# A change to a kernel

A Trainium2 kernel in raw Bass. Each change is traced through the code before it is run; then its result is given, and at the end why.

## The inputs

From the reference program:

~~~python
D_MODEL = 1024
BATCH = 1
SEQ = 2048
DEPTH = 1
DEC_BATCH = 8
DEC_SEQ = 1
PAST_LEN = 4096
PAGE_SIZE = 128
GLA_HEADS = 4
GLA_DV = D_MODEL // 2 // GLA_HEADS
GLA_DK = GLA_DV // 2
GLA_WIDTH = GLA_HEADS * GLA_DV
GLA_KWIDTH = GLA_HEADS * GLA_DK
GLA_RANK = 16
GLA_TAU = 16.0
GLA_CHUNK = 64
SWA_HEADS = 8
SWA_HD = 64
SWA_KV_HEADS = 2
SWA_GROUP = SWA_HEADS // SWA_KV_HEADS
SWA_WIDTH = SWA_HEADS * SWA_HD
SWA_KVWIDTH = SWA_KV_HEADS * SWA_HD
WINDOW = 128
MIX_WIDTH = GLA_WIDTH + SWA_WIDTH
EPS = 1e-6
NEG_INF = -1e30
SPLITS = (GLA_KWIDTH, GLA_KWIDTH, GLA_WIDTH, GLA_WIDTH, GLA_RANK,
          SWA_WIDTH, SWA_KVWIDTH, SWA_KVWIDTH, SWA_WIDTH)
IN_WIDTH = sum(SPLITS)
SPLIT_POINTS = [int(o) for o in np.cumsum(SPLITS)[:-1]]
kernel_name = "hymba_gla_swa_sink_step"
_drawn_inputs = setup_inputs
def setup_inputs(seed: int = 0) -> dict:
    key = jax.random.key(seed)
    ks = jax.random.split(key, 16)
    w_buf = min(WINDOW, PAST_LEN)
    f32 = jnp.float32
    return {
        "x_prompt": jax.random.normal(ks[0], (BATCH, SEQ, D_MODEL), f32),
        "x_sample": jax.random.normal(ks[1], (DEC_BATCH, DEC_SEQ, D_MODEL), f32),
        "state_gla": 0.5 * jax.random.normal(ks[2], (DEPTH, DEC_BATCH, GLA_HEADS, GLA_DK, GLA_DV), f32),
        "cache_win_k": jax.random.normal(ks[3], (DEPTH, DEC_BATCH, w_buf, SWA_KV_HEADS, SWA_HD), f32),
        "cache_win_v": jax.random.normal(ks[4], (DEPTH, DEC_BATCH, w_buf, SWA_KV_HEADS, SWA_HD), f32),
        "norm_in": 1.0 + 0.01 * jax.random.normal(ks[5], (DEPTH, D_MODEL), f32),
        "w_in": jax.random.normal(ks[6], (DEPTH, D_MODEL, IN_WIDTH), f32) * D_MODEL ** -0.5,
        "w_gate_up": jax.random.normal(ks[7], (DEPTH, GLA_RANK, GLA_KWIDTH), f32) * GLA_RANK ** -0.5,
        "b_gate": 0.1 * jax.random.normal(ks[8], (DEPTH, GLA_KWIDTH), f32),
        "gla_norm": 1.0 + 0.01 * jax.random.normal(ks[9], (DEPTH, GLA_DV), f32),
        "attn_sinks": 0.5 * jax.random.normal(ks[10], (DEPTH, SWA_HEADS), f32),
        "w_out": jax.random.normal(ks[11], (DEPTH, MIX_WIDTH, D_MODEL), f32) * MIX_WIDTH ** -0.5,
        "norm_f": 1.0 + 0.01 * jax.random.normal(ks[12], (D_MODEL,), f32),
    }
def setup_inputs(seed=0):
    import zlib
    import numpy as np
    out = dict(_drawn_inputs(seed))
    spreads = {}
    factors = {'norm_in': 3.645, 'gla_norm': 40.334, 'attn_sinks': 64.0, 'norm_f': 33.31}
    for name, (base, spread) in spreads.items():
        noise = np.random.default_rng([zlib.crc32(name.encode()), seed]).standard_normal(out[name].shape)
        drawn = base * np.exp(spread * noise) if base else spread * noise
        out[name] = __import__('jax').numpy.asarray(drawn.astype(out[name].dtype))
    for name, factor in factors.items():
        out[name] = (out[name] * factor).astype(out[name].dtype)
    return out
~~~

## The kernel

This version passes the check below. Parts that the changes do not touch are left out, as marked.

~~~python
from contextlib import ExitStack
import concourse.bass as bass
from concourse import mybir
F32 = mybir.dt.float32
F16 = mybir.dt.float16
BF16 = mybir.dt.bfloat16
I32 = mybir.dt.int32
ALU = mybir.AluOpType
ACT = mybir.ActivationFunctionType
AX = mybir.AxisListType
P = 128
D = 1024
DT = D // P
SEQ = 2048
NT = SEQ // P
NS = 8
EPS = 1e-6
TAU = 16.0
HG, DK, DV = 4, 64, 128
FT = HG * DK // P
KVH, GRP, HD = 2, 4, 64
RANK = 16
GROUPS = [("gqk", 512), ("sq", 512), ("sklow", 272), ("gv", 512), ("gg", 512), ("sg", 512)]
COL = {}
# ... lines 25 to 47 left out
class Tile:
    def __init__(self, off, j=None):
        self.off, self.j = off, j
        self.p = off % 2
    @property
    def n(self):
        return self.off if self.j is None else self.j * 2 + self.off
    def __add__(self, d):
        return Tile(self.off + d, self.j)
    @property
    def static(self):
        return self.j is None
    @property
    def tokens(self):
        return NS if self.static and self.off == NT else P
    @property
    def sample(self):
        return self.static and self.off == NT
class Events:
    def __init__(self, sem, names):
        self.sem, self.names = sem, names
    def at(self, name, t):
        return t.n * len(self.names) + (self.names.index(name) + 1)
    def wait(self, eng, name, t):
# ... lines 72 to 82 stand in the diff
    def _in_head(self, t):
        return t.static and t.off < 2
    def bank(self, name, t):
        if self._in_head(t):
            return self.banks[self.head.index((name, t.off)) % 2]
        return self.banks[(len(self.order) * t.p + self._index(name, t)) % 2]
    def wait_full(self, eng, name, t):
        if self._in_head(t):
            eng.wait_ge(self.full, self.head.index((name, t.off)) + 1)
        else:
            eng.wait_ge(self.full, t.n * len(self.order) + (self._index(name, t) + 1))
    def wait_freed(self, eng, name, t):
        who = dict(self._list(t))[name]
        if self._in_head(t):
            before = self.head[:self.head.index((name, t.off)) + 1]
            eng.wait_ge(self.freed[who], sum(1 for u, _ in before if dict(self.order)[u] == who))
            return
        total = sum(1 for _, w in self.order if w == who)
        rank = [u for u, w in self._list(t) if w == who].index(name) + 1
        eng.wait_ge(self.freed[who], t.n * total + rank)
    def wait_free(self, eng, name, t):
# ... lines 104 to 112 left out
        else:
            self.wait_freed(eng, self.order[len(self.order) + i - 2][0], t + -1)
# ... lines 115 to 119 left out
def hymba_step_kernel(nc, xT_d, xq_d, xsT_d, xs_d, w_d, gin_d, gout_d, wgu_d, bg_d, sink_d, normf_d, normfT_d,
                      state_d, kcT_d, vc_d, sinks_s_d, ident_d, tri_d, lvl_d, leafscan_d, band_d, older_d, window_d,
                      y_d, ys_d, Sp_d, kp_d, vp_d, Ss_d, ksT_d, vs_d):
    with ExitStack() as ctx:
        def sb(name, shape, dt=F32):
            return ctx.enter_context(nc.sbuf_tensor(name, shape, dt))
        def sem(name):
            return ctx.enter_context(nc.semaphore(name))
# ... lines 128 to 136 left out
        gq = sb("gla_q", [P, 2, FT, P])
        gk = sb("gla_k", [P, 2, FT, P])
        gv = sb("gla_v", [P, 2, HG * DV])
# ... lines 140 to 145 left out
        glow = sb("g_low", [P, 2, RANK])
        S_bd = sb("gla_state", [P, FT, 2, DV])
        normf = sb("norm_f", [P, D])
        normfT = sb("norm_f_T", [P, DT])
        flex = sb("flex", [P, 8192])
        stage = [flex[:, 4096 * s:4096 * s + 4096] for s in range(2)]
        stage += [w[:, :, :].rearrange("p d c -> p (d c)").bitcast(F32) for w in (wo_hi, wo_lo)]
        at = [0]
        def part(n):
            at[0] += n
            return flex[:, at[0] - n:at[0]]
        xres = part(D)
        QE = part(4 * FT * P).rearrange("p (l f h c) -> p l f h c", l=4, f=FT, h=2)
        gates = part(D)
        PT = part(2 * 2 * 2 * P).bitcast(F16).rearrange("p (s m l h c) -> p s m l h c", s=2, m=2, l=2, h=2)
        KST = part(HG * DK)
        at[0] = 4096
        EX = part(8 * FT * P).rearrange("p (s f c) -> p s f c", s=8, f=FT)
        PR = part(2 * 2 * P).rearrange("p (s h c) -> p s h c", s=2, h=2)
        QL = part(FT * P).rearrange("p (f c) -> p f c", f=FT)
        AT = part(HG * P).rearrange("p (h c) -> p h c", h=HG)
        bsum = part(FT * P).rearrange("p (f c) -> p f c", f=FT)
        assert at[0] <= 8192
        lsum = sb("decay_sum_leaf", [P, FT, P])
        ogT_hi = sb("ogT_hi", [P, DT, P], F16)
        ogT_lo = sb("ogT_lo", [P, DT, P], F16)
        junk = sb("junk", [P, D], BF16)
        glT = sb("g_lowT", [RANK, P])
        ident = sb("ident", [P, P])
# ... lines 175 to 179 left out
        lvlmask = sb("level_mask", [P, 4, DK])
# ... lines 181 to 184 left out
        wgu = sb("w_gate_up", [RANK, HG * DK])
        bg = sb("b_gate", [P, FT])
# ... lines 187 to 202 left out
        banks = [ctx.enter_context(nc.psum_tensor(f"bank{i}", [P, 512], F32)) for i in range(8)]
        accS, accG = banks[6], banks[7]
# ... lines 205 to 223 left out
        pj = Ring(banks[0:2], sem("proj_full"), {"act": sem("proj_freed_act"), "dve": sem("proj_freed_dve")},
                  [("bc", "dve"), ("gqk", "act"), ("sq", "act"), ("sklow", "dve"), ("gv", "dve"),
                   ("gg", "act"), ("sg", "act")],
                  [("bc", "dve"), ("gqk", "act"), ("sq", "act"), ("sklow", "dve"), ("gv", "dve"), ("low", "act"),
# ... lines 228 to 230 left out
                  [("bc", 0), ("sklow", 0), ("bc", 1), ("gqk", 0), ("sklow", 1), ("gqk", 1), ("sq", 0), ("sq", 1),
                   ("gv", 0), ("gv", 1), ("gg", 0), ("sg", 0), ("gg", 1), ("sg", 1)])
        at_ring = Ring(banks[2:4], sem("attn_full"), {"act": sem("attn_freed_act"), "dve": sem("attn_freed_dve")},
                       [("s0", "dve"), ("s1", "dve"), ("s2", "dve"), ("s3", "dve"),
# ... lines 235 to 242 stand in the diff
        dve_g = Events(sem("dve_gla"), ["mz", "la", "lc", "scan", "D", "leaf", "Q", "QF", "L16"])
        pool_g = Events(sem("pool_gla"), ["leaf", "D"])
        pool_w = Events(sem("pool_win"), ["gs"])
# ... lines 246 to 254 left out
        dve_o = Events(sem("dve_out"), ["sg", "amw", "oms", "on0", "on1", "orstd", "gg", "am", "amc", "rsc", "gsc0",
# ... lines 256 to 299 left out
        def head(u, i):
# ... lines 301 to 324 left out
        def _(sp):
# ... lines 326 to 366 left out
            def body(t):
                n = t.tokens
                if not (t.static and t.off == 0):
                    sp.wait_ge(y_out, t.n * 16)
                sp.dma_start(xres, xq_d[bass.ds(t.n, 1)].rearrange("a p c -> (a p) c")).then_inc(xres_in, 16)
                if not (t.static and t.off + 2 > NT):
                    load_x(t + 2)
                dve_o.wait(sp, "y", t)
                sp.dma_start(y_d[bass.ds(t.n, 1)].rearrange("a p c -> (a p) c"), xres).then_inc(y_out, 16)
# ... lines 376 to 405 left out
            sp.wait_ge(y_out, 16 * NT)
            sp.wait_ge(tail_out, 16 * (HG + KVH + 1 + 3 + 1))
        @block.tensor
        def _(pe):
            def split_product(out, terms, start=True, stop=True):
                last = len(terms) - 1
                for i, (a_hi, a_lo, b_hi, b_lo) in enumerate(terms):
                    nc.tensor.matmul(out, a_hi, b_hi, start=start and i == 0, stop=False)
                    nc.tensor.matmul(out, a_hi, b_lo, start=False, stop=False)
                    mm = nc.tensor.matmul(out, a_lo, b_hi, start=False, stop=stop and i == last)
                return mm
            def bc(t):
# ... lines 418 to 420 left out
                nc.tensor.matmul(pj.bank("bc", t)[:, 0:n], ones[0:n, :].broadcast_to([n, P]), diag[0:n, 0:n],
                                 start=True, stop=True).then_inc(pj.full, 1)
            def features(t, bank, at_, c0, ntile, step=P):
                n = t.tokens
                for f in range(ntile):
                    c = c0 + f * P
                    mm = split_product(bank[:, at_ + f * step:at_ + f * step + n],
# ... lines 428 to 436 left out
            def proj_rest(t, name, d0, d1=DT):
                mm = rows(t, pj.bank(name, t), 0, COL[name], 512, d0, d1)
                if d1 == DT:
                    mm.then_inc(pj.full, 1)
# ... lines 441 to 444 left out
            def proj(t, name, d1=DT, halfway=None):
# ... lines 446 to 452 left out
                if name in ("gqk", "sq"):
                    mm = features(t, bank, 0, COL[name], 2)
                    if halfway is not None:
                        bound(halfway)
                    mm = features(t, bank, 2 * P, COL[name] + 2 * P, 2)
                elif name == "gates":
                    mm = features(t, bank, 0, COL["gg"], DT, step=NS)
                elif name == "sklow":
                    features(t, bank, 0, COL[name], 1)
                    mm = rows(t, bank, P, COL[name] + P, P + RANK)
                elif halfway is not None:
                    rows(t, bank, 0, COL[name], 512, 0, DT // 2)
                    bound(halfway)
                    mm = rows(t, bank, 0, COL[name], 512, DT // 2, DT)
                else:
                    mm = rows(t, bank, 0, COL[name], 512, 0, d1)
                if d1 == DT:
                    mm.then_inc(pj.full, 1)
            def scores(t, pair):
# ... lines 472 to 474 left out
                if pair == 0:
                    pj.wait_freed(pe, "sq", t)
                    pj.wait_freed(pe, "sklow", t)
                    if not (t.static and t.off == 0):
                        win_kept.wait(pe, "win", t + -1)
                for i in range(2):
                    for h, name in enumerate(units):
                        r = h * HD
                        mm = nc.tensor.matmul(at_ring.bank(name, t)[:, i * 2 * P:(i + 1) * 2 * P],
                                              sq[r:r + HD, t.p, 2 * pair + i, :], kwin[r:r + HD, t.p, :],
                                              start=True, stop=True)
                        if i == 1:
                            mm.then_inc(at_ring.full, 1)
            def turn_probs(t, u):
# ... lines 489 to 491 left out
                bank = tr.bank(name, t)
                for i in range(2):
# ... lines 494 to 501 stand in the diff
                h = u % 2
                for i in range(2):
                    c = (u // 2 * 2 + i) * P + h * HD
                    v = v16[:, t.p, :, h * HD:h * HD + HD]
                    mm = split_product(accS[:, c:c + HD],
                                       [(PT[:, u % 2, m, 0, i, :], PT[:, u % 2, m, 1, i, :], v[:, 2 * m], v[:, 2 * m + 1])
                                        for m in range(2)])
# ... lines 509 to 516 stand in the diff
                bank = tr.bank("z", t)
                for f in range(FT):
# ... lines 519 to 524 stand in the diff
                dve_g.wait(pe, "leaf", t)
                for f in range(FT):
                    for h in range(2):
                        r = h * DK
                        mm = nc.tensor.matmul(at_ring.bank(f"leaf{h}", t)[:, f * P:f * P + P],
                                              EX[r:r + DK, S_LEAFK, f, :], QL[r:r + DK, f, :], start=True, stop=True)
                        if f == FT - 1:
                            mm.then_inc(at_ring.full, 1)
            def level_scores(t, name, l0):
                at_ring.wait_free(pe, name, t)
                dve_g.wait(pe, "QF", t)
                bank = at_ring.bank(name, t)
                for l in range(2):
                    for f in range(FT):
                        c = (l * FT + f) * P
                        mm = nc.tensor.matmul(bank[:, c:c + P], EX[:, l0 + l, f, :],
                                              QE[:, l0 + l, f].rearrange("p h c -> p (h c)"), start=True, stop=True)
                mm.then_inc(at_ring.full, 1)
            def turn_keys(t):
                tr.wait_free(pe, "KST", t)
                dve_g.wait(pe, "QF", t)
                for f in range(FT):
                    tp = nc.tensor.transpose(tr.bank("KST", t)[:, f * P:f * P + P], EX[:, S_STATE, f, :], ident[:, :])
                tp.then_inc(tr.full, 1)
            def gla_out(t):
                if not (t.static and t.off == 0):
                    dve_o.wait(pe, "gg", t + -1)
                    tr.wait_freed(pe, "SU", t + -1)
# ... lines 553 to 558 left out
                for h in range(HG):
                    mm = nc.tensor.matmul(accG[:, h * DV:h * DV + DV], AT[:, h, :],
                                          gv[:, t.p, h * DV:h * DV + DV], start=False, stop=h == HG - 1,
                                          skip_group_check=True)
                mm.then_inc(pe_o.sem, 1)
            def state_update(t):
                tr.wait_free(pe, "SU", t)
                tr.wait_freed(pe, "KST", t)
                bank = tr.bank("SU", t)
                for h in range(HG):
                    r, f = DK * (h % 2), h // 2
                    mm = nc.tensor.matmul(bank[r:r + DK, f * DV:f * DV + DV], KST[:, h * DK:h * DK + DK],
                                          gv[:, t.p, h * DV:h * DV + DV], start=True, stop=True)
                mm.then_inc(tr.full, 1)
            def turn_out(t, g):
# ... lines 574 to 576 left out
                dve_o.wait(pe, f"gsc{g}", t)
# ... lines 578 to 581 left out
                tp.then_inc(tr.full, 1)
            def out_proj(t, g):
# ... lines 584 to 586 left out
                if g == 0:
                    tr.wait_freed(pe, "og1", t)
# ... lines 589 to 592 left out
                split_product(at_ring.bank(name, t)[0:n, :],
                              [(ogT_hi[:, f, 0:n], ogT_lo[:, f, 0:n], wo_hi[:, f, c:c + 512], wo_lo[:, f, c:c + 512])
                               for f in range(DT)]).then_inc(at_ring.full, 1)
# ... lines 596 to 599 left out
            def s_turn_low():
                bank = s_begin("low")
                pj.wait_freed(pe, "sklow", S)
                nc.tensor.transpose(bank[0:RANK, 0:NS], glow[0:NS, S.p, :], ident[0:NS, 0:NS]).then_inc(pj.full, 1)
            def s_gate_up():
                bank = s_begin("z")
                pj.wait_freed(pe, "low", S)
                for f in range(FT):
                    mm = nc.tensor.matmul(bank[:, f * NS:f * NS + NS], wgu[:, f * P:f * P + P], glT[:, 0:NS],
                                          start=True, stop=True)
                mm.then_inc(pj.full, 1)
            def s_turn_keys():
# ... lines 612 to 614 left out
                tp.then_inc(pj.full, 1)
            def s_scores(i):
                bank = s_begin(f"sc{i}")
                after(pe, "dve_qs")
                for b in range(4):
                    mm = nc.tensor.matmul(bank[0:8, b * P:b * P + P], s_qs[:, 4 * i + b, :], s_kT[:, 4 * i + b, :],
                                          start=True, stop=True)
                mm.then_inc(pj.full, 1)
            def s_outer(r):
                bank = s_begin(f"kv{r}")
                after(pe, "dve_km")
                for b in range(2):
                    for h in range(HG):
                        c, o = (2 * b + h // 2) * DV, DK * (h % 2)
                        mm = nc.tensor.matmul(bank[o:o + DK, c:c + DV], s_km[:, 2 * r + b, h * DK:h * DK + DK],
                                              gv[0:NS, S.p, h * DV:h * DV + DV], start=True, stop=True)
                mm.then_inc(pj.full, 1)
            def s_turn_probs():
# ... lines 633 to 636 left out
                tp.then_inc(pj.full, 1)
            def s_values():
# ... lines 639 to 641 left out
                for b in range(NS):
                    mm = nc.tensor.matmul(bank[:, 8 * b:8 * b + 8], s_v[:, b, :], s_pT[:, b, :], start=True, stop=True)
                mm.then_inc(pj.full, 1)
            def s_gla_out():
# ... lines 646 to 648 left out
                for b in range(NS):
                    for f in range(FT):
                        c = b * HG + f * 2
                        mm = nc.tensor.matmul(bank[:, c:c + 2], s_state[:, b, f, :], s_q2[:, f, b, :],
                                              start=True, stop=True)
                mm.then_inc(pj.full, 1)
            def s_sum(name, step, src):
                bank = s_begin(name)
                after(pe, step)
                nc.tensor.matmul(bank[:, 0:src.shape[1]], ones[:, :].broadcast_to([P, P]), src, start=True, stop=True
                                 ).then_inc(pj.full, 1)
            def s_out_proj():
                bank = s_begin("y")
                after(pe, "dve_lo")
                for k in range(DT):
                    c = k * P
                    mm = split_product(bank[:, k * NS:k * NS + NS],
                                       [(wo_hi[:, f, c:c + P], wo_lo[:, f, c:c + P], s_ogh[:, f, :], s_ogl[:, f, :])
                                        for f in range(DT)])
                mm.then_inc(pj.full, 1)
# ... lines 669 to 672 left out
            proj(Tile(0), "sklow")
# ... lines 674 to 676 left out
            proj(Tile(1), "sklow")
            proj(Tile(1), "gqk")
            proj(Tile(0), "sq", halfway=4)
# ... lines 680 to 700 stand in the diff
                turn_probs(t, 1)
                scores(t, 1)
                if not early:
                    proj(nxt, "sklow")
                values(t, 0)
                values(t, 1)
                turn_probs(t, 2)
                turn_probs(t, 3)
                if early:
                    proj(nxt, "gg", 3)
                leaf_scores(t)
                if early:
                    proj_rest(nxt, "gg", 3, 6)
                else:
                    proj(nxt, "gv")
                values(t, 2)
                level_scores(t, "L1", 0)
# ... lines 718 to 727 stand in the diff
                    proj_rest(nxt, "gg", 3)
                proj(nxt, "sg", 5)
                turn_out(t, 0)
                turn_out(t, 1)
                proj_rest(nxt, "sg", 5)
                out_proj(t, 0)
                if not (t.static and t.off + 2 > NT):
                    bc(t + 2)
# ... lines 736 to 744 stand in the diff
            turn_probs(t, 0)
            turn_probs(t, 1)
            scores(t, 1)
# ... lines 748 to 781 left out
        def _(act):
# ... lines 783 to 792 left out
            def split_u(t):
                n = t.tokens
                pj.wait_freed(act, "bc", t)
                if not (t.static and t.off < 2):
                    pj.wait_full(act, "sg", t + -2)
                nc.scalar.copy(u_hi[:, t.p, :, 0:n], xT[:, :, 0:n]).then_inc(act_u.sem, 1)
            def take_qk(t):
# ... lines 800 to 803 left out
                nc.scalar.activation(gk[:, t.p, :, 0:n], bank[:, 2:4, 0:n], ACT.Identity,
                                     scale=inv[:, 0:1]).then_inc(pj.freed["act"], 1)
            def take_sq(t):
# ... lines 807 to 809 left out
                nc.scalar.activation(sq[:, t.p, :, 0:n], bank[:, :, 0:n], ACT.Identity,
                                     scale=invq[:, 1:2]).then_inc(pj.freed["act"], 1)
            def take_gate(t, g):
                n, name = t.tokens, ("gg", "sg")[g]
                pj.wait_full(act, name, t)
                if g == 0 and not (t.static and t.off == 0):
                    tr.wait_full(act, "og1", t + -1)
                nc.scalar.activation(gates[0:n, g * 512:g * 512 + 512], pj.bank(name, t)[0:n, :], ACT.Silu,
                                     scale=inv[0:n, 4 + g:5 + g]).then_inc(pj.freed["act"], 1)
# ... lines 819 to 826 stand in the diff
                act_g.wait(act, "ez", t)
                nc.scalar.activation(EX[:, 1], EX[:, 1], ACT.Ln, bias=1.0).then_inc(act_g.sem, 1)
            def decays(t):
                dve_g.wait(act, "scan", t)
                nc.scalar.activation(EX[:, S_INTER], bsum[:, :, :], ACT.Exp, scale=1 / TAU)
                nc.scalar.activation(dec[:, :].unsqueeze(2), bsum[:, :, P - 1:P], ACT.Exp, scale=1 / TAU)
                pool_g.wait(act, "leaf", t)
                nc.scalar.activation(EX[:, S_LEAFK], EX[:, S_LEAFQ], ACT.Exp, scale=-1 / TAU)
                nc.scalar.activation(EX[:, S_LEAFQ], EX[:, S_LEAFQ], ACT.Exp, scale=1 / TAU).then_inc(act_g.sem, 1)
                pool_g.wait(act, "D", t)
                dve_g.wait(act, "D", t)
                nc.scalar.activation(EX[:, 0:5], EX[:, 0:5], ACT.Exp, scale=1 / TAU).then_inc(act_g.sem, 1)
            def probs(t, u):
                at_ring.wait_freed(act, f"s{u}", t)
                for i in range(2):
                    k = head(u, i)
# ... lines 843 to 856 left out
            def take_kst(t):
                tr.wait_full(act, "KST", t)
                nc.scalar.copy(KST[:, :], tr.bank("KST", t)[:, 0:2 * P]).then_inc(tr.freed["act"], 1)
            def head_norm(t):
# ... lines 861 to 866 left out
                dve_o.wait(act, "oms", t)
# ... lines 868 to 870 left out
            def take_out(t, g):
# ... lines 872 to 874 left out
                nc.scalar.copy(ogT_hi[:, 4 * g:4 * g + 4, 0:n], bank[:, :, 0:n]).then_inc(act_o.sem, 1)
            def final_norm(t):
# ... lines 877 to 880 left out
                dve_o.wait(act, "hms", t)
# ... lines 882 to 908 left out
            def s_low():
                pj.wait_full(act, "low", S)
                nc.scalar.copy(glT[:, 0:NS], pj.bank("low", S)[0:RANK, 0:NS]).then_inc(pj.freed["act"], 1)
            def s_take_gates():
# ... lines 913 to 915 left out
                nc.scalar.activation(s_gates[:, 4:8], bank[:, 4:8], ACT.Silu, scale=inv[:, 5:6]
                                     ).then_inc(pj.freed["act"], 1)
# ... lines 918 to 938 left out
            for dst, src in ((ident[:, :], ident_d), (gin[:, :], gin_d)):
# ... lines 940 to 945 left out
            sum_w(1)
            for i in range(NG):
# ... lines 948 to 954 stand in the diff
                if i + 2 < NG:
                    sum_w(i + 2)
# ... lines 957 to 963 left out
                if i == 4:
                    take_sq(Tile(0))
# ... lines 966 to 975 stand in the diff
                    act.wait_ge(w_lo_done, NG)
                    act.wait_ge(w_lo_pool, NG)
                    probs_hi(t, 0)
                    probs_hi(t, 1)
                    take_gate(t, 0)
                    take_gate(t, 1)
                    nc.scalar.preload_act_table_set(LOG_EXP_SET)
                else:
# ... lines 984 to 999 stand in the diff
                    norm_rows(t + 2)
# ... lines 1001 to 1020 stand in the diff
            probs_hi(t, 2)
            probs_hi(t, 3)
# ... lines 1023 to 1035 left out
        def _(dve):
# ... lines 1037 to 1046 left out
            def mean_square(t):
                s = xst[0:t.tokens, t.p]
                act_u.wait(dve, "ssq", t)
                V.tensor_scalar(s[:, 1:2], s[:, 0:1], 1.0 / D, EPS, ALU.mult, ALU.add).then_inc(dve_u.sem, 1)
            def norm_x(t):
# ... lines 1052 to 1056 left out
                V.tensor_scalar(diag[0:n, 0:n], ident[0:n, 0:n], s[:, 5:6], None, ALU.mult).then_inc(dve_u.sem, 1)
            def scale_u(t):
# ... lines 1059 to 1061 left out
                V.tensor_tensor(xT[:, :, 0:n], xT[:, :, 0:n], bcast(pj.bank("bc", t)[:, 0:n], 1, DT),
                                ALU.mult).then_inc(pj.freed["dve"], 1)
# ... lines 1064 to 1068 left out
            def take_kv(t):
                n = t.tokens
                pj.wait_full(dve, "sklow", t)
# ... lines 1072 to 1078 left out
                V.tensor_scalar(glow[0:n, t.p, :], bank[0:n, 2 * P:2 * P + RANK], inv[0:n, 2:3], None,
                                ALU.mult).then_inc(pj.freed["dve"], 1)
            def split_v(t):
                v = v16[:, t.p]
                pj.wait_freed(dve, "sklow", t)
                V.tensor_copy(v[:, 0], vf[:, t.p])
                V.tensor_tensor(vdiff[:, :], vf[:, 1 - t.p], vf[:, t.p], ALU.subtract).then_inc(dve_v.sem, 1)
                dve_v.wait(dve, "vd", t)
                V.tensor_tensor(v[:, 1], vf[:, t.p], v[:, 0], ALU.subtract)
                V.tensor_copy(v[:, 2], vdiff[:, :]).then_inc(dve_v.sem, 1)
                dve_v.wait(dve, "vh", t)
                V.tensor_tensor(v[:, 3], vdiff[:, :], v[:, 2], ALU.subtract).then_inc(dve_v.sem, 1)
            def take_gv(t):
                n = t.tokens
                pj.wait_full(dve, "gv", t)
                V.tensor_scalar(gv[0:n, t.p, :], pj.bank("gv", t)[0:n, :], inv[0:n, 3:4], None,
                                ALU.mult).then_inc(pj.freed["dve"], 1)
            def take_z(t):
                tr.wait_full(dve, "z", t)
                bank = tr.bank("z", t)
                for f in range(FT):
# ... lines 1100 to 1105 stand in the diff
                dve_g.wait(dve, "mz", t)
                V.tensor_tensor(EX[:, 2], EX[:, 2], EX[:, 1], ALU.subtract).then_inc(dve_g.sem, 1)
                dve_g.wait(dve, "la", t)
                V.tensor_scalar(EX[:, 3], EX[:, 2], LEAF_FLOOR * TAU, None, ALU.max).then_inc(dve_g.sem, 1)
                dve_g.wait(dve, "lc", t)
                for f in range(FT):
                    V.tensor_tensor_scan(bsum[:, f, :], leafscan[:, 0, :], EX[:, 2, f, :], 0.0, ALU.mult, ALU.add)
                    sc = V.tensor_tensor_scan(lsum[:, f, :], leafscan[:, 1, :], EX[:, 3, f, :], 0.0, ALU.mult, ALU.add)
                sc.then_inc(dve_g.sem, 1)
                dve_g.wait(dve, "scan", t)
                for l in range(DVE_LEVELS):
                    level_differences(V, l)
                V.tensor_tensor(EX[:, S_STATE], bsum[:, :, P - 1:P].broadcast_to([P, FT, P]), bsum[:, :, :],
                                ALU.subtract).then_inc(dve_g.sem, 1)
            def factors(t):
                act_g.wait(dve, "leaf", t)
                V.tensor_tensor(QL, gq[:, t.p], EX[:, S_LEAFQ], ALU.mult)
                V.tensor_tensor(EX[:, S_LEAFK], EX[:, S_LEAFK], gk[:, t.p], ALU.mult).then_inc(dve_g.sem, 1)
                act_g.wait(dve, "E", t)
                for l, s in enumerate(LEVELS):
                    for h in range(2):
                        r = h * DK
                        late = lambda ap: ap.rearrange("p f (b c) -> p f b c", c=2 * s)[:, :, :, s:2 * s]
                        V.tensor_tensor(QE[r:r + DK, l, :, h, :].rearrange("p f (b c) -> p f b c", c=s),
                                        late(gq[r:r + DK, t.p]), late(EX[r:r + DK, l]), ALU.mult)
                V.tensor_tensor(EX[:, S_INTER], EX[:, S_INTER], gq[:, t.p], ALU.mult).then_inc(dve_g.sem, 1)
                dve_g.wait(dve, "Q", t)
                V.tensor_tensor(EX[:, 0:5], EX[:, 0:5], bcast(gk[:, t.p], 1, 5), ALU.mult).then_inc(dve_g.sem, 1)
            def assemble_leaves(t):
                for h in range(2):
                    at_ring.wait_full(dve, f"leaf{h}", t)
                    V.tensor_tensor(heads_of(h), at_ring.bank(f"leaf{h}", t)[:, 0:FT * P].rearrange(
                        "p (f c) -> p f c", f=FT), bcast(leafmask[:, :], 1, FT), ALU.mult
                                    ).then_inc(at_ring.freed["dve"], 1)
            def assemble_levels(t):
# ... lines 1141 to 1145 left out
                V.tensor_copy(AT[64:96, :, 96:128], lv[64:96, 1, :, 32:64]).then_inc(at_ring.freed["dve"], 1)
# ... lines 1147 to 1151 left out
                masked_copy(t, 2).then_inc(dve_g.sem, 1)
                dve_g.wait(dve, "L16", t)
                V.tensor_copy(kwin[HD:P, 1 - t.p, 0:P], kwin[HD:P, t.p, P:2 * P]).then_inc(win_kept.sem, 1)
                masked_copy(t, 3).then_inc(at_ring.freed["dve"], 1)
# ... lines 1156 to 1164 left out
            def update_state(t):
                tr.wait_full(dve, "SU", t)
# ... lines 1167 to 1172 left out
                up.then_inc(tr.freed["dve"], 1)
            def row_max(t, u):
# ... lines 1175 to 1190 left out
                m.then_inc(at_ring.freed["dve"], 1)
            def take_pt(t, u):
                act_p.wait(dve, f"h{u}", t)
                V.scalar_tensor_tensor(out=PT[:, u % 2, 0, 1], in0=tr.bank(f"pt{u}", t)[:, 0:2 * P].rearrange(
                    "p (h c) -> p h c", h=2), scalar=P_TOP, in1=PT[:, u % 2, 0, 0], op0=ALU.mult, op1=ALU.subtract
                                       ).then_inc(tr.freed["dve"], 1)
# ... lines 1197 to 1220 left out
            def gate_gla(t):
# ... lines 1222 to 1226 left out
                for h in range(HG):
                    g = gates[0:n, h * DV:h * DV + DV]
                    gg = V.scalar_tensor_tensor(out=g, in0=accG[0:n, h * DV:h * DV + DV], scalar=o[:, 5, h:h + 1],
# ... lines 1230 to 1437 left out
            def s_residual():
# ... lines 1439 to 1455 left out
                s_freed(V.tensor_scalar(s_hn[:, 1, :], pj.bank("hs", S)[:, 0:NS], 1.0 / D, EPS, ALU.mult, ALU.add))
# ... lines 1457 to 1474 left out
            row_bound(1)
            for i in range(NG):
# ... lines 1477 to 1483 stand in the diff
                if i + 1 < NG:
                    scale_w(i + 1)
# ... lines 1486 to 1491 left out
                if i == 2:
                    take_kv(Tile(1))
                    split_v(Tile(1))
                if i + 2 < NG:
                    row_bound(i + 2)
                if i == 0:
                    take_kv(Tile(0))
                    split_v(Tile(0))
# ... lines 1500 to 1510 left out
            dve.wait_ge(w_lo_pool, NG)
            V.memset(QE, 0.0).then_inc(init, 1)
# ... lines 1513 to 1530 stand in the diff
                take_pt(t, 3)
                assemble_leaves(t)
                denominators(t)
# ... lines 1534 to 1540 stand in the diff
                mean_heads(t)
                update_state(t)
                gate_gla(t)
                scale_rows(t)
                take_out(t, 0)
# ... lines 1546 to 1562 stand in the diff
            V.tensor_scalar(vdiff[:, :], vf[:, t.p, :], inv[:, 2:3], 1.0 / V_UNIT, ALU.mult, ALU.mult
                            ).then_inc(v_last, 1)
# ... lines 1565 to 1571 stand in the diff
            assemble_leaves(t)
            denominators(t)
            assemble_levels(t)
# ... lines 1575 to 1602 left out
        def _(pool):
# ... lines 1604 to 1613 left out
            def differences(t):
                dve_g.wait(pool, "scan", t)
                b = lsum[:, :, :].rearrange("p f (b c) -> p (f b) c", c=LEAF)
                G.tensor_tensor(EX[:, S_LEAFQ].rearrange("p f (b c) -> p (f b) c", c=LEAF), b,
                                b[:, :, LEAF // 2 - 1:LEAF // 2].broadcast_to([P, FT * P // LEAF, LEAF]),
                                ALU.subtract).then_inc(pool_g.sem, 1)
                for l in range(DVE_LEVELS, len(LEVELS)):
                    late = level_differences(G, l)
                late.then_inc(pool_g.sem, 1)
            def gates_over_sums(t):
                dve_w.wait(pool, "rden", t)
                pj.wait_freed(pool, "sg", t)
                g = gates[:, 512:1024].rearrange("p (h c) -> p h c", h=8)
# ... lines 1627 to 1637 stand in the diff
def _columns():
    import numpy as np
    heads = np.concatenate([np.arange(HD) + HD * (GRP * kv + f) for f in range(GRP) for kv in range(KVH)])
    gq, gk, gv, gg, low, sq, sk, sv, sg = np.split(
        np.arange(IN_W), np.cumsum([256, 256, 512, 512, 16, 512, 128, 128]))
    return [np.concatenate([gq, gk]), sq[heads], np.concatenate([sk, sv, low]), gv, gg, sg[heads]], heads
# ... lines 1644 to 1716 left out
~~~

## The check

Each version is built for the chip and then run in the instruction-level simulator with its race detector on. The run must end, and the outputs must be finite and agree with the reference within bounds. A version can fail by a data race, a semaphore race, a deadlock, NaN or inf, wrong values, a read of memory that it has not written, or a refusal by the build. The simulator fills memory that was never written with NaN and refuses most reads of bytes that still belong to an earlier tile.

## Change 1, to the kernel above

~~~diff
--- before.py
+++ after.py
@@ -72,11 +72,14 @@
         if not (t.static and t.off < 0):
             eng.wait_ge(self.sem, self.at(name, t))
 class Ring:
-    def __init__(self, banks, full, freed, order, tail=None, head=None):
+    def __init__(self, banks, full, freed, order, tail=None, head=None, last=None):
         self.banks, self.full, self.freed, self.order = banks, full, freed, order
+        self.last = order if last is None else last
         self.tail = order if tail is None else tail
         self.head = [(u, n) for n in range(2) for u, _ in order] if head is None else head
     def _list(self, t):
+        if t.static and t.off == NT - 1:
+            return self.last
         return self.tail if t.sample else self.order
     def _index(self, name, t):
         return [u for u, _ in self._list(t)].index(name)
@@ -235,8 +238,14 @@
                         ("leaf0", "dve"), ("leaf1", "dve"), ("L1", "dve"), ("L2", "dve"),
                         ("y0", "dve"), ("y1", "dve")])
         tr = Ring(banks[4:6], sem("turn_full"), {"act": sem("turn_freed_act"), "dve": sem("turn_freed_dve")},
-                  [("glT", "act"), ("z", "dve"), ("pt0", "dve"), ("pt1", "dve"), ("pt2", "dve"), ("pt3", "dve"),
-                   ("KST", "act"), ("SU", "dve"), ("og0", "dve"), ("og1", "dve")])
+                  [("pt0", "dve"), ("pt1", "dve"), ("pt2", "dve"), ("pt3", "dve"), ("KST", "act"),
+                   ("glT", "act"), ("z", "dve"), ("SU", "dve"), ("og0", "dve"), ("og1", "dve")],
+                  last=[("pt0", "dve"), ("pt1", "dve"), ("pt2", "dve"), ("pt3", "dve"), ("KST", "act"),
+                        ("SU", "dve"), ("og0", "dve"), ("og1", "dve")])
+        low_turned = sem("first_low_turned")
+        low_taken = sem("first_low_taken")
+        z_full = sem("first_z_full")
+        z_taken = sem("first_z_taken")
         act_u = Events(sem("act_norm"), ["ssq", "ln", "exp", "hi"])
         dve_u = Events(sem("dve_norm"), ["ms", "n0", "n1", "rstd", "diag", "lo"])
         act_g = Events(sem("act_gla"), ["az", "ez", "l1", "leaf", "E"])
@@ -494,8 +503,11 @@
                     tp = nc.tensor.transpose(bank[:, i * P:i * P + P], PR[:, u % 2, i, :], ident[:, :])
                 tp.then_inc(tr.full, 1)
             def values(t, u):
-                if u == 0 and not (t.static and t.off == 0):
-                    dve_o.wait(pe, "sg", t + -1)
+                if u == 0:
+                    if t.static and t.off == 0:
+                        pe.wait_ge(z_taken, 1)
+                    else:
+                        dve_o.wait(pe, "sg", t + -1)
                 if u == 0:
                     dve_v.wait(pe, "vl", t)
                 dve_p.wait(pe, f"k{u}", t)
@@ -509,8 +521,9 @@
                 mm.then_inc(pe_pv.sem, 1)
             def turn_low(t):
                 tr.wait_free(pe, "glT", t)
-                pj.wait_freed(pe, "sklow", t)
-                nc.tensor.transpose(tr.bank("glT", t)[0:RANK, 0:P], glow[:, t.p, :], ident[:, :]).then_inc(tr.full, 1)
+                pj.wait_freed(pe, "sklow", t + 1)
+                nc.tensor.transpose(tr.bank("glT", t)[0:RANK, 0:P], glow[:, 1 - t.p, :], ident[:, :]
+                                    ).then_inc(tr.full, 1)
             def gate_up(t):
                 tr.wait_free(pe, "z", t)
                 tr.wait_freed(pe, "glT", t)
@@ -519,6 +532,15 @@
                     mm = nc.tensor.matmul(bank[:, f * P:f * P + P], wgu[:, f * P:f * P + P], glT[:, :],
                                           start=True, stop=True)
                 mm.then_inc(tr.full, 1)
+            def first_turn_low():
+                pj.wait_freed(pe, "sklow", Tile(0))
+                nc.tensor.transpose(accS[0:RANK, 0:P], glow[:, 0, :], ident[:, :]).then_inc(low_turned, 1)
+            def first_gate_up():
+                pe.wait_ge(low_taken, 1)
+                for f in range(FT):
+                    mm = nc.tensor.matmul(accS[:, (f + 1) * P:(f + 2) * P], wgu[:, f * P:f * P + P], glT[:, :],
+                                          start=True, stop=True)
+                mm.then_inc(z_full, 1)
             def leaf_scores(t):
                 for h in range(2):
                     at_ring.wait_free(pe, f"leaf{h}", t)
@@ -680,21 +702,19 @@
             proj(Tile(1), "sq")
             bound(5)
             proj(Tile(0), "gv")
-            turn_low(Tile(0))
+            first_turn_low()
             proj(Tile(1), "gv")
             bound(6)
             proj(Tile(0), "gg")
             pe.wait_ge(init, 1)
-            gate_up(Tile(0))
+            first_gate_up()
             scores(Tile(0), 0)
             proj(Tile(0), "sg", halfway=7)
             def body(t):
                 nxt = t + 1
                 early = t.static and t.off == 0
                 if not early:
-                    turn_low(t)
                     proj(nxt, "gqk")
-                    gate_up(t)
                     scores(t, 0)
                     proj(nxt, "sq")
                 turn_probs(t, 0)
@@ -718,10 +738,12 @@
                 values(t, 3)
                 level_scores(t, "L2", 2)
                 turn_keys(t)
+                turn_low(t)
                 if early:
                     proj_rest(nxt, "gg", 6)
                 else:
                     proj(nxt, "gg", 3)
+                gate_up(t)
                 gla_out(t)
                 state_update(t)
                 if not early:
@@ -736,9 +758,7 @@
                 out_proj(t, 1)
             iterations(pe, body)
             t = Tile(NT - 1)
-            turn_low(t)
             proj(S, "gqk")
-            gate_up(t)
             scores(t, 0)
             proj(S, "sq")
             proj(S, "sklow")
@@ -819,8 +839,14 @@
             def take_low(t):
                 tr.wait_full(act, "glT", t)
                 nc.scalar.copy(glT[:, :], tr.bank("glT", t)[0:RANK, 0:P]).then_inc(tr.freed["act"], 1)
+            def first_take_low():
+                act.wait_ge(low_turned, 1)
+                nc.scalar.copy(glT[:, :], accS[0:RANK, 0:P]).then_inc(low_taken, 1)
             def log_gate(t):
-                tr.wait_freed(act, "z", t)
+                if t.static and t.off == 0:
+                    act.wait_ge(z_taken, 1)
+                else:
+                    tr.wait_freed(act, "z", t + -1)
                 nc.scalar.activation(EX[:, 1], EX[:, 0], ACT.Abs).then_inc(act_g.sem, 1)
                 act_g.wait(act, "az", t)
                 nc.scalar.activation(EX[:, 1], EX[:, 1], ACT.Exp, scale=-1.0).then_inc(act_g.sem, 1)
@@ -948,7 +974,7 @@
                 if i == 5:
                     take_sq(Tile(1))
                 if i == 6:
-                    take_low(Tile(0))
+                    first_take_low()
                 hi_w(i)
                 if i == 1:
                     split_u(Tile(1))
@@ -966,10 +992,10 @@
             def body(t):
                 nxt = t + 1
                 early = t.static and t.off == 0
-                if not early:
-                    take_low(t)
+                if early:
+                    log_gate(t)
+                else:
                     take_qk(nxt)
-                log_gate(t)
                 probs(t, 0)
                 probs(t, 1)
                 if early:
@@ -984,16 +1010,19 @@
                     take_sq(nxt)
                     probs_hi(t, 0)
                     probs_hi(t, 1)
-                decays(t)
+                if early:
+                    decays(t)
                 probs(t, 2)
                 probs(t, 3)
                 probs_hi(t, 2)
                 probs_hi(t, 3)
                 sink_term(t)
                 take_kst(t)
+                take_low(t)
                 if not (t.static and t.off + 2 > NT):
                     square_rows(t + 2)
                 head_norm(t)
+                log_gate(nxt)
                 take_out(t, 0)
                 take_out(t, 1)
                 if not (t.static and t.off + 2 > NT):
@@ -1001,20 +1030,18 @@
                 take_gate(nxt, 0)
                 take_gate(nxt, 1)
                 nc.scalar.preload_act_table_set(LOG_EXP_SET)
+                decays(nxt)
                 if not (t.static and t.off + 2 > NT):
                     split_u(t + 2)
                 final_norm(t)
             iterations(act, body)
             t = Tile(NT - 1)
-            take_low(t)
             take_qk(S)
-            log_gate(t)
             probs(t, 0)
             probs(t, 1)
             take_sq(S)
             probs_hi(t, 0)
             probs_hi(t, 1)
-            decays(t)
             probs(t, 2)
             probs(t, 3)
             s_low()
@@ -1100,6 +1127,14 @@
                     z = V.tensor_scalar(EX[:, 0, f, :], bank[:, f * P:f * P + P], bg[:, f:f + 1], None, ALU.add)
                 z.then_inc(tr.freed["dve"], 1)
                 tr.wait_freed(dve, "z", t)
+                V.tensor_scalar(EX[:, 2], EX[:, 0], 0.0, None, ALU.min).then_inc(dve_g.sem, 1)
+            def first_take_z():
+                dve.wait_ge(z_full, 1)
+                for f in range(FT):
+                    z = V.tensor_scalar(EX[:, 0, f, :], accS[:, (f + 1) * P:(f + 2) * P], bg[:, f:f + 1], None,
+                                        ALU.add)
+                z.then_inc(z_taken, 1)
+                dve.wait_ge(z_taken, 1)
                 V.tensor_scalar(EX[:, 2], EX[:, 0], 0.0, None, ALU.min).then_inc(dve_g.sem, 1)
             def sums(t):
                 act_g.wait(dve, "l1", t)
@@ -1477,7 +1512,7 @@
                 if i == NG - 1:
                     dve.wait_ge(w_lo_done, i)
                     dve.wait_ge(w_lo_pool, i)
-                    take_z(Tile(0))
+                    first_take_z()
                     row_max(Tile(0), 0)
                     row_max(Tile(0), 1)
                 lo_w(i, 0)
@@ -1513,18 +1548,18 @@
             def body(t):
                 nxt = t + 1
                 early = t.static and t.off == 0
-                if not early:
-                    take_z(t)
+                if early:
+                    sums(t)
+                else:
                     row_max(t, 0)
                     row_max(t, 1)
-                sums(t)
                 take_pt(t, 0)
                 take_pt(t, 1)
                 row_max(t, 2)
                 row_max(t, 3)
                 if early:
                     dve.wait_ge(init, 2)
-                factors(t)
+                    factors(t)
                 take_pt(t, 2)
                 if not early:
                     take_kv(nxt)
@@ -1534,7 +1569,7 @@
                 assemble_levels(t)
                 if not early:
                     take_gv(nxt)
-                    split_v(nxt)
+                take_z(t)
                 if not (t.static and t.off + 2 > NT):
                     mean_square(t + 2)
                 gate_window(t)
@@ -1546,17 +1581,19 @@
                 take_out(t, 1)
                 if not (t.static and t.off + 2 > NT):
                     norm_x(t + 2)
+                sums(nxt)
+                if not early:
+                    split_v(nxt)
                 if not (t.static and t.off + 2 > NT):
                     scale_u(t + 2)
                     split_u(t + 2)
                 residual(t)
+                factors(nxt)
                 final_norm(t)
             iterations(dve, body)
             t = Tile(NT - 1)
-            take_z(t)
             row_max(t, 0)
             row_max(t, 1)
-            sums(t)
             take_pt(t, 0)
             take_pt(t, 1)
             take_kv(S)
@@ -1565,7 +1602,6 @@
             row_max(t, 2)
             row_max(t, 3)
             take_gv(S)
-            factors(t)
             take_pt(t, 2)
             take_pt(t, 3)
             s_take_z()
@@ -1627,11 +1663,12 @@
                 G.tensor_tensor(g, g, bcast(wst[:, 5, :], 2, HD), ALU.mult).then_inc(pool_w.sem, 1)
             for i in range(NG):
                 lo_w(i)
+            differences(Tile(0))
             def body(t):
-                differences(t)
                 gates_over_sums(t)
+                differences(t + 1)
             iterations(pool, body)
-            body(Tile(NT - 1))
+            gates_over_sums(Tile(NT - 1))
             after(pool, "dve_am")
             G.partition_all_reduce(s_am[:, 1, :], s_am[:, 0, :], P, bass.bass_isa.ReduceOp.max
                                    ).then_inc(smp["pool"].sem, 1)
~~~

### Trace

1. Hunks in order.
- `Ring` gains `last`, returned by `_list` for static NT-1.
- `tr` order becomes pt0-3, KST, glT, z, SU, og0, og1. `last` drops glT and z. Four new semaphores.
- `values`: u=0 of tile 0 waits `z_taken`.
- `turn_low(t)` reads `glow[:, 1 - t.p]`. `first_turn_low` and `first_gate_up` use accS.
- PE preamble and body: `turn_low` and `gate_up` go after `turn_keys`, for the next tile. The tail drops them.
- ACT: `first_take_low`; `log_gate(nxt)` after `head_norm`; `decays(nxt)` after the gates.
- DVE: `first_take_z`; `take_z(t)` after `assemble_levels`; `sums(nxt)`, `split_v(nxt)` and `factors(nxt)` late.
- Pool: `differences(Tile(0))` first, then gates and `differences(t + 1)`.

2. Does issue order match the `tr` list? PE body: turn_probs 0-3, turn_keys, turn_low, gate_up, state_update, turn_out 0 and 1. That is exactly the list. ACT frees KST then glT (`take_kst`, `take_low`), 2 per tile. DVE frees pt0-3, z, SU, og0, og1, 8 per tile, and its body runs take_pt, take_z, update_state, take_out. Banks: pt0 4, pt1 5, pt2 4, pt3 5, KST 4, glT 5, z 4, SU 5, og0 4, og1 5. z waits for KST freed, SU for glT freed, og0 for z freed.

3. Last tile, n=15: the full base is 150, the DVE base 120 (`total` comes from `self.order`), the ACT base 30. Tiles 0 to 14 did 10, 8 and 2 each, so the bases agree. In `last`, SU has index 5 and DVE rank 5, so 125; DVE has then done 120+4+1. og0 is 6, og1 is 7. Banks: 10·1+5 is odd, so bank 5, and KST is in bank 4. `gla_out` asks SU of NT-2: 14·8+6=118, correct. The branch of `wait_free` for i≥2 is left out. `pj` has a tail with other names, such as "low", which only a lookup through `_list` can resolve, but the line itself is unseen. `pj` and `at_ring` get `last = order`, so they are unchanged.

4. Head: the default head is two copies of `order`, so tiles 0 and 1 give counts 1-20 and tile 2 starts at 20. Tile 0 now puts its glT and z inside body(0), where `turn_low(t)` stands with no `early` guard. Counts stay whole.

5. Event counters. DVE tile 0: mz in `first_take_z`, la lc scan D, leaf Q QF under `early`, L16 in assemble_levels. Then take_z(0) gives 10 = mz of tile 1, `sums(nxt)` 11-14, `factors(nxt)` 15-17, and body(1) L16 18. Body(14) produces 15's eight, and the tail `assemble_levels(t)` the ninth. ACT: az ez l1 leaf E of 0, then log_gate(1) and decays(1), five per tile. Pool: two per tile. No duplicate and no gap.

6. Tile 0 in accS. `first_turn_low` writes columns 0-127; ACT waits `low_turned`, PE waits `low_taken` before columns 128-383, DVE waits `z_full`, and `values(t,0)` waits `z_taken`. So PE and a reader never share bank 6. `start=True` on the later value products overwrites. The transpose and the two matmuls use fp32, legal in PSUM. Each semaphore receives one increment. Which bank `bound(6)`, issued between the two, uses is left out; no printed line puts it in bank 6.

7. `glow`: turn_low(t) wants tile t+1 and waits `pj.wait_freed(pe, "sklow", t + 1)`. For t=0 that is Tile(1), taken in the preamble. For t=1, take_kv(2) writes glow[0] and turn_low(1) reads glow[1-1]=0. For t=14, glow[1] is tile 15. The sample's glow[0] is written later, after turn_low(13) read slot 0 long before. glT: take_low(t) waits for a transpose that PE issued after the previous gate_up, and PE matmuls complete in program order per the Trainium skill's TensorE page.

8. Are EX slots overwritten while tile t still reads them? take_z(t) writes EX 0 and 2 after z full. PE issued level_scores L1, L2 and turn_keys before gate_up, so their reads are over. `log_gate(nxt)` writes EX 1 after `tr.wait_freed(act, "z", t + -1)`, that is z of t, so the same proof holds. EX 3, bsum, lsum and S_STATE are written by `sums(nxt)`, after DVE passed take_out(t,1), hence after gla_out(t). ACT's and Pool's earlier reads of bsum and lsum are proved by act_g "E" in factors(t), which itself waited for pool "D".

9. S_INTER and `dec`: `decays(nxt)` waits `dve_g.wait(act, "scan", t)`. DVE reached that after update_state(t) and gate_gla(t), so dec of t has been used and gla_out has read S_INTER. Does update_state(t+1) see its own dec? decays(t+2) needs scan(t+2), after update_state(t+1). Yes. S_LEAFK and S_LEAFQ: leaf_scores(t) ended before assemble_leaves(t).

10. `factors(nxt)` writes QL and QE: readers are leaf_scores(t) and level_scores(t), proved by the full waits in both assembles. It reads gq/gk of nxt: take_qk(nxt) precedes log_gate(nxt) on ACT, and act_g "leaf" covers it. In body(1) take_qk(2) overwrites gq[0]; factors(0) precedes take_z(0), on which log_gate(1) waited. Closed. In the tail take_qk(S) writes slot 0 and tile 15 uses slot 1, whose factors already ran.

11. `split_v(nxt)` late: inputs vf of nxt and t are unchanged until the next take_kv; `values(nxt,0)` waits "vl". v16[nxt.p] was last read by values(t-1). Tile 1 is split in the preamble, and `if not early` keeps it single.

12. Cycle hunt in body(t). PE gate_up needs ACT take_low, which stands right behind take_kst. DVE take_z needs gate_up; PE's gla_out needs AT, finished by DVE before take_z. ACT head_norm needs "oms", and DVE reaches mean_heads after take_z with no need of log_gate. DVE take_out 0 needs ACT's copy, after log_gate(nxt), whose need z was freed earlier. sums(nxt) needs l1, already issued. ACT decays(nxt) needs scan, D and Pool; Pool's gates_over_sums(t) needs rden and sg freed, both earlier. DVE scale_u comes after sums, and ACT split_u after decays. DVE's residual needs out_proj, which needs nothing later. ACT's final_norm waits "hms" while DVE factors(nxt) waits only decays(nxt), issued before it. No cycle.

13. Activation tables: log_gate(nxt) follows head_norm, before Silu; decays(nxt) follows the preload of LOG_EXP_SET. Startup: `dve.wait_ge(w_lo_done, i)` and `dve.wait_ge(w_lo_pool, i)` still guard the staging area before first_take_z writes EX.

14. Tail: s_low writes glT after gate_up(14) was read. The SP waits and sample buffers are left out; the moved events keep their numbers, but a proxy use of one there cannot be seen.

15. Weighing: no fault found. The riskiest access is EX slots 0-2 being refilled while tile t is in flight, closed by `tr.wait_full(dve, "z", t)` behind turn_keys on PE. Next is accS as scratch, closed by `pe.wait_ge(z_taken, 1)`. The forecast is that the check is met.

Verdict before the run: it passes the check (chance of passing: 84 in 100).

### Result

The version failed with a data race.

~~~text
RaceCondition: Single-core race (core 0)
WRITE(flex) without proper synchronization with prior op READ(flex) which is PE instruction #701, but this WRITE is only synchronized with PE instructions through #694.
Prior Instruction I-1037 :  PE Matmult wait:S[turn_freed_act]>=1 out=[dt.float32@bank5_set:[[512, 64], [1, 128]]] in=[dt.float32@gla_v_set:[[1024, 128], [1, 128]], dt.float32@flex_set+4096:[[8192, 128], [1, 64]]] start_tensor_calc=True stop_tensor_calc=True tile_size=(128, 64) tile_position=(0, 0) 
Current Instruction I-11298 : DVE TensorScalarPtr wait:S[turn_full]>=7 out=[dt.float32@flex_set+4096:[[8192, 128], [1, 128]]] in=[dt.float32@bank4_set:[[512, 128], [1, 128]], dt.float32@b_gate_set:[[2, 128], [1, 1]]] op0=AluOpType.add reverse0=False op1=AluOpType.bypass reverse1=False apply_transpose=False is_tensor_scalar_addr=False is_scalar_tensor_tensor=False is_tensor_tensor_scan=False negate_second_output=False 
~~~

## Trying a fix

`KST` takes `flex` columns 4096 to 4351; then `at[0] = 4096` places `EX` there, so `KST` is `EX` slot 0. The earlier access, PE #701, is a matmul of `state_update(Tile(0))` reading `KST` into bank 5. The current one, on DVE, is `take_z`, writing `EX[:, 0]` after `turn_full` 7, which proves PE only through #694. The change issues `gate_up(t)` before `state_update(t)` and `take_z(t)` before `update_state(t)`, so nothing keeps tile t's keys until they are read. A repair must make z's full count follow `state_update`. Issuing `gate_up` after it, `take_z` after `update_state`, and listing SU before z does so, with DVE frees in list order. Moving `KST` would depend on left-out uses of `flex`. No other printed `part` overlaps `EX`.

~~~diff
--- before.py
+++ after.py
@@ -240,5 +240,5 @@
         tr = Ring(banks[4:6], sem("turn_full"), {"act": sem("turn_freed_act"), "dve": sem("turn_freed_dve")},
                   [("pt0", "dve"), ("pt1", "dve"), ("pt2", "dve"), ("pt3", "dve"), ("KST", "act"),
-                   ("glT", "act"), ("z", "dve"), ("SU", "dve"), ("og0", "dve"), ("og1", "dve")],
+                   ("glT", "act"), ("SU", "dve"), ("z", "dve"), ("og0", "dve"), ("og1", "dve")],
                   last=[("pt0", "dve"), ("pt1", "dve"), ("pt2", "dve"), ("pt3", "dve"), ("KST", "act"),
                         ("SU", "dve"), ("og0", "dve"), ("og1", "dve")])
@@ -744,7 +744,7 @@
                 else:
                     proj(nxt, "gg", 3)
-                gate_up(t)
                 gla_out(t)
                 state_update(t)
+                gate_up(t)
                 if not early:
                     proj_rest(nxt, "gg", 3)
@@ -1570,5 +1570,4 @@
                 if not early:
                     take_gv(nxt)
-                take_z(t)
                 if not (t.static and t.off + 2 > NT):
                     mean_square(t + 2)
@@ -1576,4 +1575,5 @@
                 mean_heads(t)
                 update_state(t)
+                take_z(t)
                 gate_gla(t)
                 scale_rows(t)
~~~

z's full count becomes 8 in tile 0 and follows every read of `KST`. SU reuses KST's bank and z reuses glT's; og0 and og1 then wait for SU and z. DVE frees SU fifth and z sixth, and the last tile still has SU at index 5, rank 5. `mean_heads` needs no z, and `log_gate(nxt)` follows `head_norm`, so no cycle appears. The remaining risk is a later race hidden by this one, perhaps through a left-out scratch view. Chance of passing: 80 in 100.

The patched version passed the check.

The run confirms that the order closes the race and that the counts still fit; it was not run on a chip. The patch cures the fault. It moves `gate_up(t)` behind `state_update(t)` and `take_z(t)` behind `update_state(t)`; both still stand in body(t) and prepare the next tile, as the change intended. "A repair must make z's full count follow `state_update`" is false: with z still before SU, `tr.wait_full(dve, "SU", t)` in front of the writes of `take_z` would also put them after the reads of `KST` (not run). `KST` outside `EX` would need no such order. By the printed carving `bsum` ends at 7680, which leaves room for it below 8192, but whether left-out lines use those columns cannot be seen. "`mean_heads` needs no z" rests on left-out lines.

## Why change 1 failed

The rule comes from the race detector's message: a write must be synchronized with every earlier read of the same bytes by another engine, whatever name the reader uses. Before the change, PE issued the next tile's `gate_up` after `state_update`, so z full also proved the reads of `KST` over. A chip could be harmed too: the Trainium skill's architecture page says that engines synchronize only through semaphores, and z values could replace keys before the state update reads them (not run).

The trace in hindsight. Step 8 went wrong. It asked whether EX slots are overwritten while still read, and answered "PE issued level_scores L1, L2 and turn_keys before gate_up, so their reads are over." That covers only readers that use the name `EX`. It took one name per byte range and did not add up `part(n)`.

Step 2 wrote out z before SU without asking what SU reads. `state_update` takes `KST[:, h * DK:h * DK + DK]`, after `gate_up` in the failing version's PE body.

Step 15 repeated the error: it named slots 0-2 as the riskiest access and closed them with `tr.wait_full(dve, "z", t)`, which is one count short of SU in tile 0. The choice of access was right, the closing line was not. In the patched version the same line is enough, because z comes after SU. The bank and count figures of steps 2 and 3 hold for the failing version.

To carry over. When a change moves a write to a carved buffer earlier, or a read of one later, add up the carving offsets, list every name over those bytes, and check that the write is ordered after the earlier reads under each of those names.
